# A change to a kernel

A Trainium2 kernel in raw Bass. Each change is traced through the code before it is run; then its result is given, and at the end why.

## The inputs

From the reference program:

~~~python
D_MODEL = 1024
BATCH = 1
SEQ = 2048
DEPTH = 2
CHUNK = 64
D_MIX = D_MODEL
HEAD_DIM = 64
ATT_WIDTH = D_MIX // 2
ATT_HEADS = ATT_WIDTH // HEAD_DIM
ATT_KV_HEADS = ATT_HEADS // 4
ATT_GROUP = ATT_HEADS // ATT_KV_HEADS
KV_WIDTH = ATT_KV_HEADS * HEAD_DIM
WINDOW = 128
WINDOW_CHUNKS = WINDOW // CHUNK
POOL_WIDTH = D_MIX // 4
POOL_WINDOWS = (2, 4, 8, 16)
POOL_GROUPS = len(POOL_WINDOWS)
POOL_GROUP_DIM = POOL_WIDTH // POOL_GROUPS
RET_WIDTH = D_MIX // 4
RET_HEADS = RET_WIDTH // HEAD_DIM
ROPE_BASE = 10000.0
IN_SIZES = (ATT_WIDTH, KV_WIDTH, KV_WIDTH, POOL_WIDTH, RET_WIDTH, RET_WIDTH, RET_WIDTH, RET_WIDTH)
D_IN = sum(IN_SIZES)
IN_SPLITS = [int(s) for s in np.cumsum(IN_SIZES)[:-1]]
N_EXPERTS = 32
N_EXPERT_GROUPS = 8
EXPERTS_PER_GROUP = N_EXPERTS // N_EXPERT_GROUPS
TOP_K = 2
D_EXPERT = D_MODEL // 2
EPS = 1e-6
kernel_name = "hybrid_swa_pool_retention_grouped_moe"
_drawn_inputs = setup_inputs
def setup_inputs(seed: int = 0) -> dict:
    key = jax.random.key(seed)
    ks = jax.random.split(key, 16)
    f32 = jnp.float32
    n = lambda k, shape, sc: jax.random.normal(k, shape, f32) * sc
    return {
        "x": n(ks[0], (BATCH, SEQ, D_MODEL), 1.0),
        "norm_mix": 1.0 + n(ks[1], (DEPTH, D_MODEL), 0.1),
        "w_in": n(ks[2], (DEPTH, D_MODEL, D_IN), D_MODEL ** -0.5),
        "q_norm": 1.0 + n(ks[3], (DEPTH, HEAD_DIM), 0.1),
        "k_norm": 1.0 + n(ks[4], (DEPTH, HEAD_DIM), 0.1),
        "sinks": n(ks[5], (DEPTH, ATT_HEADS), 0.5),
        "pool_w": n(ks[6], (DEPTH, POOL_GROUPS, POOL_GROUP_DIM, POOL_GROUP_DIM), POOL_GROUP_DIM ** -0.5),
        "pool_scale": 1.0 + n(ks[7], (DEPTH, POOL_WIDTH), 0.1),
        "w_out": n(ks[8], (DEPTH, D_MIX, D_MODEL), 0.5 * D_MIX ** -0.5),
        "norm_ffn": 1.0 + n(ks[9], (DEPTH, D_MODEL), 0.1),
        "router_w": n(ks[10], (D_MODEL, N_EXPERTS), D_MODEL ** -0.5),
        "router_b": n(ks[11], (N_EXPERTS,), 0.01),
        "w_gate": n(ks[12], (DEPTH, N_EXPERTS, D_MODEL, D_EXPERT), D_MODEL ** -0.5),
        "w_up": n(ks[13], (DEPTH, N_EXPERTS, D_MODEL, D_EXPERT), D_MODEL ** -0.5),
        "w_down": n(ks[14], (DEPTH, N_EXPERTS, D_EXPERT, D_MODEL), 0.5 * D_EXPERT ** -0.5),
    }
def setup_inputs(seed=0):
    import zlib
    import numpy as np
    out = dict(_drawn_inputs(seed))
    spreads = {}
    factors = {'sinks': 6.636}
    for name, (base, spread) in spreads.items():
        noise = np.random.default_rng([zlib.crc32(name.encode()), seed]).standard_normal(out[name].shape)
        drawn = base * np.exp(spread * noise) if base else spread * noise
        out[name] = __import__('jax').numpy.asarray(drawn.astype(out[name].dtype))
    for name, factor in factors.items():
        out[name] = (out[name] * factor).astype(out[name].dtype)
    return out
~~~

## The kernel

This version passes the check below. Parts that the changes do not touch are left out, as marked.

~~~python
from contextlib import ExitStack
import numpy as np
import concourse.bass as bass
from concourse import mybir
P = 128
SEQ, D, DEPTH = 2048, 1024, 2
TILES = SEQ // P
DC = D // P
DIN = 2048
HD = 64
QW, KVW, UW, RW = 512, 128, 256, 256
Q0, K0, V0 = 0, QW, QW + KVW
U0 = V0 + KVW
RQ0 = U0 + UW
RV0, RG0 = RQ0 + 2 * RW, RQ0 + 3 * RW
NE, DE = 32, 512
FC = DE // P
NT = 168
WIDTHS = (NT,) * 6 + (160,) * 2 + (155,) * 2 + (150,) * 3 + (140,) * 3 + (135,) * 8 + (P,) * 8
GROUPS = tuple(-(-w // 32) for w in WIDTHS)
TURN_GROUPS = sum(GROUPS)
LANE_GROUPS = tuple(sum(GROUPS[b::2]) for b in range(2))
GMAX = max(GROUPS)
PIECE = D // 4
ROUNDS = -(-SEQ // NT)
STRIDE = ROUNDS * NT
PADS = 512
EPS = 1e-6
BIG = 1e30
FIRST = 4096
ARENA = 25016
WINDOWS = (2, 4, 8, 16)
F32 = mybir.dt.float32
I32 = mybir.dt.int32
U32 = mybir.dt.uint32
ALU = mybir.AluOpType
ACT = mybir.ActivationFunctionType
X = mybir.AxisListType.X
CONSTS = {}
# ... lines 40 to 46 left out
NCONST = _at
def constant_arrays():
    c = np.zeros((P, NCONST), np.float64)
    def put(name, a):
        at, n = CONSTS[name]
        c[:, at:at + n] = np.asarray(a, np.float64).reshape(P, n)
# ... lines 53 to 72 left out
    put("rev8", np.tile(8 - np.arange(8), (P, 1)))
    put("rev32", np.tile(32 - np.arange(32), (P, 1)))
    put("slot0", np.tile(STRIDE * np.arange(NE), (P, 1)))
    put("thr", np.tile(np.arange(ROUNDS), (P, 1)))
    put("keys", np.tile(32 - np.arange(32) + FIRST * 32 * (np.arange(32) == 0), (P, 1)))
    put("place32", np.tile(np.arange(32), (P, 1)))
    put("per_width", np.tile(1.0 / np.array(WIDTHS), (P, 1)))
    put("offset", np.tile((1.015 + FIRST * (np.arange(32) == 0)) / np.array(WIDTHS), (P, 1)))
    put("token", i)
    put("quarter", np.tile(i // 32, (1, GMAX)))
# ... lines 83 to 85 left out
    at = (np.arange(SEQ) % P + 1)[:, None]
    scale = np.concatenate([gamma[None] ** at, gamma[None] ** -at * HD ** -0.5], 1)
# ... lines 88 to 90 left out
    return {"consts": c.astype(np.float32), "rot": rot.reshape(SEQ, 512).astype(np.float32),
            "pads": pads}
def by_quarters(a, axis):
    n = a.ndim - axis - 1
    a = a.reshape(a.shape[:axis] + (4, DC, 32) + a.shape[axis + 1:])
    return a.swapaxes(axis + 1, axis + 2).reshape(a.shape[:axis] + (D,) + a.shape[a.ndim - n:])
def by_chunks(a):
    return a.reshape(a.shape[:-1] + (4, DC, 32)).swapaxes(-3, -2).reshape(a.shape)
# ... lines 99 to 112 left out
def program(nc, x, small, w_in, w_out, w_gate, w_up, w_down, consts_d, rot_d, pads_d, out):
    hrows = nc.dram_tensor("hrows", (SEQ + PADS, D), F32).ap()
    table = nc.dram_tensor("table", (NE * STRIDE, 2), I32).ap()
    hpieces, opieces = (t.rearrange("t (a c) -> (t a) c", a=4) for t in (hrows, out))
    with ExitStack() as ctx:
        def sb(name, cols, dt=F32):
            return ctx.enter_context(nc.sbuf_tensor(name, [P, cols], dt))
        def sem(name):
            return ctx.enter_context(nc.semaphore(name))
        bank = [ctx.enter_context(nc.psum_tensor(f"bank{i}", [P, 512], F32)) for i in range(8)]
        bA, bB, bC, bD, bE, bF, bIP0, bIP1 = bank
        bIP = [bIP0, bIP1]
        cst = sb("cst", NCONST)
        def const(name, p0=0, p1=P):
            at, n = CONSTS[name]
            return cst[p0:p1, at:at + n]
        ident, before, ones, causal = (const(n) for n in ("ident", "before", "ones", "causal"))
        pool_cur = const("pool_cur").rearrange("p (g n) -> p g n", g=4)
        pool_first = const("pool_first").rearrange("p (g n) -> p g n", g=4)
        pool_prev = const("pool_prev").rearrange("p (g n) -> p g n", g=4)
        wts = sb("wts", 24576)
        win = wts[:, 0:16384].rearrange("p (n d c) -> p n d c", n=4, d=DC)
        wout = wts[:, 16384:24576].rearrange("p (d c) -> p d c", d=DC)
        wexp = wts[:, :].rearrange("p (b g n) -> p b g n", b=2, g=3)
        par = sb("par", 2 * DC + 2 + 8 + 256 + 2 + 256 + 32 + DC)
        gmix8, gffn = par[:, 0:8], par[:, 8:16]
        qg, kg, sink = par[:, 16:17], par[:, 17:18], par[:, 18:26]
        pw = par[:, 26:282].rearrange("p (j e) -> p j e", j=2)
        pscale = par[:, 282:284]
        rw = par[:, 284:540].rearrange("p (d e) -> p d e", d=DC)
        rb = par[:, 540:572]
        gffn8 = par[:, 572:580]
        qgs = sb("qgs", 1)
        base = sb("base", 32)
        rounds = sb("rounds", 1, I32)
        tab = sb("tab", NE * GMAX * 2, I32)[:, :].rearrange("p (i g c) -> p i g c", i=NE, g=GMAX)
        quarter = sb("quarter", GMAX, I32)
        order = sb("order", 32, I32)
        stat = sb("stat", 64)
        rf = [stat[:, 62 + k:63 + k] for k in range(2)]
        newton = sb("newton", 48)
        tok = sb("tok", 2)
        arena = sb("arena", ARENA)
        used = {"mix": 0, "moe": 0}
        def part(phase, n):
            at = used[phase]
            used[phase] = at + n
            assert used[phase] <= ARENA, used
            return arena[:, at:at + n]
        xf, xq = part("mix", D), part("mix", D)
        xr = [part("mix", D) for _ in range(2)]
# ... lines 164 to 189 left out
        r32, oh1, oh2, pick, slots, junk = (part("mix", 32) for _ in range(6))
        g2, g2n = part("mix", 16).rearrange("p (g k) -> p g k", g=8), part("mix", 16).rearrange("p (g k) -> p g k", g=8)
        g8 = [part("mix", 8) for _ in range(6)]
        slotf = part("mix", 2)
        sloti = [sb(f"sloti{b}", 2, I32) for b in range(2)]
        pay = [sb(f"pay{b}", 4, I32) for b in range(2)]
        xg, ysb = ([part("moe", GMAX * PIECE) for _ in range(2)] for _ in range(2))
        xT_all = [part("moe", DC * 32 * GMAX) for _ in range(2)]
        sgm_all, hTm_all = (part("moe", FC * NT) for _ in range(2))
        piece = part("moe", NE * GMAX).bitcast(I32).rearrange("p (i g) -> p i g", i=NE)
        consts_full, pad_rows = sem("consts_full"), sem("pad_rows")
        par_full, wout_full = sem("par_full"), sem("wout_full")
        win_full = [sem(f"win_full{n}") for n in range(4)]
        xr_full, rt_full = ([sem(f"{n}_full{b}") for b in range(2)] for n in ("xr", "rt"))
        xf_full, xq_full, xq_turned = sem("xf_full"), sem("xq_full"), sem("xq_turned")
        x_stored, h_stored, table_clear = sem("x_stored"), sem("h_stored"), sem("table_clear")
        w_full = [[sem(f"w_full{g}{b}") for b in range(2)] for g in range(3)]
        tab_full = [sem(f"tab_full{b}") for b in range(2)]
        slots_written, added = sem("slots_written"), sem("added")
        gathered = [sem(f"gathered{b}") for b in range(2)]
        sumsq_f, rf_ready, hT_ready = sem("sumsq_f"), sem("rf_ready"), sem("hT_ready")
        proj_psum, proj_ready = sem("proj_psum"), sem("proj_ready")
        qk_ready, rope_ready, pe_qkrT = sem("qk_ready"), sem("rope_ready"), sem("pe_qkrT")
        qkT_ready, rT_ready, pe_scores = sem("qkT_ready"), sem("rT_ready"), sem("pe_scores")
        neg_max, exp_done, probs_ready = sem("neg_max"), sem("exp_done"), sem("probs_ready")
        inner_ready, pe_h2T, h2T_ready, pe_router = sem("inner_ready"), sem("pe_h2T"), sem("h2T_ready"), sem("pe_router")
        pe_ykv, kvd_read, ysq_ready, z_ready = sem("pe_ykv"), sem("kvd_read"), sem("ysq_ready"), sem("z_ready")
        exp_gate, silu_ready, yc_ready = sem("exp_gate"), sem("silu_ready"), sem("yc_ready")
        pe_pT, pT_ready, pe_lin, pool_ready = sem("pe_pT"), sem("pT_ready"), sem("pe_lin"), sem("pool_ready")
        pe_ycT, ycT_ready, pe_pv, attn_ready = sem("pe_ycT"), sem("ycT_ready"), sem("pe_pv"), sem("attn_ready")
# ... lines 220 to 229 left out
        x_turned, xT_ready = sem("x_turned"), sem("xT_ready")
        y_turned, y_scaled = sem("y_turned"), sem("y_scaled")
# ... lines 232 to 234 left out
        def gu_at(f, k, w):
            n = 2 * f + k
            return (bC, bD, bE)[n // 3][:, (n % 3) * w:(n % 3) * w + w]
        def at_width(tile, w):
            n = tile.shape[1] // NT
            return tile[:, 0:n * w].rearrange("p (n w) -> p n w", w=w)
        def xT_at(b, w):
            return xT_all[b].rearrange("p (n w) -> p n w", n=DC)[:, :, 0:w]
        def windows(tile, at, n, stride, w):
            g = -(-w // 32)
            step = w // g
            first = tile[:, at:at + 32]
            return bass.AP(first.tensor, first.offset, [first.ap[0], [stride, n], [step, g], [1, 32]])
        def groups_to(i):
            return sum(GROUPS[:i])
        def lane_groups_to(i):
            return sum(GROUPS[i % 2:i + 1:2])
        def wait_alone(e, s, value):
            e.wait_ge(s, value)
            e.sem_inc(passed, 1)
        def steps(e, run):
            run(0, 0, True, False, False)
            run(1, 1, True, True, False)
            with e.Fori(0, (TILES - 4) // 2) as i:
                run(i * 2 + 2, 0, True, True, True)
                run(i * 2 + 3, 1, True, True, True)
            run(TILES - 2, 0, True, True, True)
            run(TILES - 1, 1, True, True, True)
            run(TILES, 0, False, True, True)
            run(TILES + 1, 1, False, False, True)
        def has_next(s):
            return not isinstance(s, int) or s < TILES - 1
        def experts(run):
            for i in range(NE):
                run(i, i // 2, i % 2, WIDTHS[i])
        def half_count(l, s, b):
            if isinstance(s, int):
                return l * (TILES // 2 * 16) + (s // 2 + 1) * 16
            return l * (TILES // 2 * 16) + s * 8 + (16 if b == 0 else 8)
        def read_rounds(e, l):
            wait_alone(e, rounds_ready, l + 1)
            return e.value_load(rounds[0:1, 0:1], min_val=1, max_val=ROUNDS)
        def rows(t):
            return bass.ds(t * P, P)
        @block.sync
        def _(e):
# ... lines 281 to 283 left out
            with e.Fori(0, DEPTH) as l:
                h0 = e.snap(halves)
                def load_x(dst, full, t):
                    with e.If(l == 0):
                        e.dma_start(dst, x[rows(t), :]).then_inc(full, 16)
                    with e.Else():
                        e.dma_start(dst, out[rows(t), :]).then_inc(full, 16)
                def load_par():
                    e.dma_start(par[:, :], small[bass.ds(l, 1)].rearrange("o p n -> p (o n)")).then_inc(par_full, 16)
                def load_pieces(t):
                    with e.If(l == 0):
                        for a in range(4):
                            e.dma_start(xq[32 * a:32 * a + 32, :].rearrange("p (g c) -> p g c", g=4),
                                        x[rows(t), PIECE * a:PIECE * a + PIECE].rearrange("(g s) c -> s g c", g=4)).then_inc(xq_full, 16)
                    with e.Else():
                        for a in range(4):
                            e.dma_start(xq[32 * a:32 * a + 32, :].rearrange("p (g c) -> p g c", g=4),
                                        out[rows(t), PIECE * a:PIECE * a + PIECE].rearrange("(g s) c -> s g c", g=4)).then_inc(xq_full, 16)
                with e.If(l == 0):
                    load_pieces(0)
# ... lines 304 to 315 left out
                def rest():
                    e.dma_start(win[:, 3], w_in[bass.ds(l, 1), :, 1536:2048].rearrange(
                        "o (p d) c -> p (o d) c", p=P)).then_inc(win_full[3], 16)
                    e.dma_start(wout[:, :, :], w_out[bass.ds(l, 1)].rearrange(
                        "o (d p) c -> p (o d) c", p=P)).then_inc(wout_full, 16)
                    with e.If(l == 0):
                        wait_alone(e, x_adds, 1)
                        for k in range(PADS // P):
                            e.dma_start(hrows[SEQ + k * P:SEQ + (k + 1) * P, :], h2n).then_inc(pad_rows, 16)
                            e.dma_start(out[SEQ + k * P:SEQ + (k + 1) * P, :], h2n).then_inc(pad_rows, 16)
                    e.dma_start(table.rearrange("(p n) k -> p (n k)", p=P),
                                pads_d.rearrange("(p n) k -> p (n k)", p=P)).then_inc(table_clear, 16)
                def step(s, b, front, back, tail):
                    t0 = l * TILES + s
                    if tail:
                        wait_alone(e, h2n_ready, t0 - 1)
                        e.dma_start(hrows[rows(s - 2), :], h2n).then_inc(h_stored, 16)
                    if isinstance(s, int) and s == TILES:
                        wait_alone(e, proj_psum, (l + 1) * TILES * 4)
# ... lines 335 to 350 left out
                    if back:
                        wait_alone(e, x_new, t0 * 2)
                        e.dma_start(out[rows(s - 1), :], xr[1 - b]).then_inc(x_stored, 16)
                def load_weights(i, b, n=None):
                    for g in range(2):
                        for k, w in enumerate((w_gate, w_up)):
                            src = w[bass.ds(l, 1), bass.ds(i, 1), :, :].rearrange("o u (p d) f -> p (o u d) f", d=DC)
                            e.dma_start(wexp[:, b, g, k * 2048:(k + 1) * 2048].rearrange("p (d f) -> p d f", d=4),
                                        src[:, 4 * g:4 * g + 4, :]).then_inc(w_full[g][b], 16)
                    if n is not None:
                        wait_alone(e, down_done, n + 1)
                    for k in range(2):
                        src = w_down[bass.ds(l, 1), bass.ds(i, 1), k * 256:(k + 1) * 256, :]
                        e.dma_start(wexp[:, b, 2, k * 2048:(k + 1) * 2048].rearrange("p (f c) -> p f c", f=2),
                                    src.rearrange("o u (f p) c -> p (o u f) c", p=P)).then_inc(w_full[2][b], 16)
                steps(e, step)
                R = read_rounds(e, l)
                wait_alone(e, slots_written, (l + 1) * TILES * 32)
                with e.Fori(0, R) as r:
                    h = e.snap(halves)
                    wait_alone(e, x_adds, h * 2 + 1)
                    def expert(i, half, b, w):
                        n = h * 2 + i
                        index = i if i == 0 else e.value_load(order[0:1, i:i + 1], min_val=0, max_val=NE - 1)
                        slot = e.snap(index * STRIDE + r * w)
                        wait_alone(e, gu_done, n * 2 + 2)
                        g = GROUPS[i]
                        for a in range(4):
                            e.dma_start(tab[32 * a:32 * a + w // g, i, 0:g, :], table[bass.ds(slot, w), :].rearrange(
                                "(g s) c -> s g c", g=g)).then_inc(tab_full[b], 16)
                        if i == 0:
                            with e.If(r > 0):
                                wait_alone(e, down_done, n + 1)
                                load_weights(i, b)
                            wait_alone(e, x_turned, h * 2 + 1)
                        else:
                            load_weights(index, b, n)
                    experts(expert)
                    e.reg_add(halves, halves, NE // 2)
            wait_alone(e, x_adds, e.snap(halves) * 2 + 1)
            e.wait_ge(x_stored, DEPTH * TILES * 16)
            e.wait_ge(h_stored, DEPTH * TILES * 16)
# ... lines 393 to 395 left out
        def _(e):
            e.memset(h2n, 0.0)
            for k in range(2):
                e.memset(v0w[k], 0.0)
                e.memset(upv[k], 0.0)
            e.memset(kTr, 0.0)
            e.drain().then_inc(x_adds, 1)
            e.wait_ge(consts_full, 16)
            e.memset(tab, 0)
            e.tensor_copy(quarter[:, :], const("quarter"))
            e.drain()
            e.tensor_copy(tab[:, :, :, 0], const("spare").unsqueeze(1).to_broadcast([P, NE, GMAX]))
            e.drain()
            halves = e.alloc_register("pool_halves")
            e.reg_mov(halves, 0)
            turns = e.alloc_register("pool_turns")
            e.reg_mov(turns, 0)
            with e.Fori(0, DEPTH) as l:
                def step(s, b, front, back, tail):
# ... lines 415 to 447 left out
                    if tail:
                        wait_alone(e, slots_ready, t0 - 1)
                        for k in range(2):
                            e.indirect_dma_start(
                                table, bass.IndirectOffsetOnAxis(ap=sloti[b][:, k:k + 1].bitcast(U32), axis=0),
                                pay[b][:, 2 * k:2 * k + 2], None).then_inc(slots_written, 16)
                        wait_alone(e, slots_written, (t0 - 1) * 32)
                        e.nop().then_inc(slots_free, 1)
                steps(e, step)
                R = read_rounds(e, l)
                wait_alone(e, h_stored, (l + 1) * TILES * 16)
                wait_alone(e, x_stored, (l + 1) * TILES * 16)
                e.wait_ge(pad_rows, PADS // P * 32)
                with e.Fori(0, R):
                    h = e.snap(halves)
                    turn = e.snap(turns)
                    def gather(i, b, w):
                        wait_alone(e, tab_full[b], h * 64 + (i // 2 + 1) * 64)
                        e.tensor_tensor(piece[:, i, 0:GROUPS[i]], tab[:, i, 0:GROUPS[i], 0], quarter[:, 0:GROUPS[i]], ALU.add)
                        e.drain()
                        if i >= 2:
                            wait_alone(e, x_turned, h * 2 + i - 1)
                        for g in range(GROUPS[i]):
                            e.indirect_dma_start(xg[b][:, g * PIECE:(g + 1) * PIECE], None, hpieces, bass.IndirectOffsetOnAxis(
                                ap=piece[:, i, g:g + 1].bitcast(U32), axis=0)).then_inc(gathered[b], 16)
                    def add(i, b, w):
                        for g in range(GROUPS[i]):
                            wait_alone(e, y_scaled, turn * TURN_GROUPS + groups_to(i) + g + 1)
                            e.indirect_dma_start(opieces, bass.IndirectOffsetOnAxis(
                                ap=piece[:, i, g:g + 1].bitcast(U32), axis=0), ysb[b][:, g * PIECE:(g + 1) * PIECE], None,
                                compute_op=ALU.add).then_inc(added, 16)
                        wait_alone(e, added, (turn * TURN_GROUPS + groups_to(i + 1)) * 16)
                        e.nop().then_inc(x_adds, 1)
                    def expert(i, half, b, w):
                        gather(i, b, w)
                        if i >= 2:
                            add(i - 2, b, WIDTHS[i - 2])
                    experts(expert)
                    for i in (NE - 2, NE - 1):
                        add(i, i % 2, WIDTHS[i])
                    e.reg_add(halves, halves, NE // 2)
                    e.reg_add(turns, turns, 1)
        @block.scalar
        def _(e):
# ... lines 492 to 496 left out
            with e.Fori(0, DEPTH) as l:
                e.wait_ge(par_full, (l + 1) * 16)
                def sumsq_front(s, b):
                    e.wait_ge(xf_full, (l * TILES + s + 1) * 16)
                    a(squares, xf, ACT.Square, accum_out=stat[:, 0:1]).then_inc(sumsq_f, 1)
                sumsq_front(0, 0)
                def step(s, b, front, back, tail):
                    t0 = l * TILES + s
                    o = 1 - b
                    if back:
# ... lines 507 to 510 left out
                        a(kTr[:, :, :, o], bD[:, 0:256].rearrange("p (g c n) -> p g c n", g=2, c=2), ACT.Copy,
                          scale=kg).then_inc(qkT_ready, 1)
                        e.wait_ge(proj_ready, t0 * 4)
                        a(eg, proj[o][:, RG0:RG0 + RW], ACT.Exp, scale=-1.0).then_inc(exp_gate, 1)
                    if front:
                        if has_next(s):
# ... lines 517 to 519 left out
                        e.wait_ge(proj_psum, t0 * 4 + 1)
                        a(proj[b][:, 0:512], bIP0[:, :], ACT.Copy, scale=rf[b]).then_inc(proj_ready, 1)
                    if back:
                        e.wait_ge(neg_max, t0)
# ... lines 524 to 529 left out
                    if front:
                        e.wait_ge(proj_psum, t0 * 4 + 2)
                        a(proj[b][:, 512:1024], bIP1[:, :], ACT.Copy, scale=rf[b]).then_inc(proj_ready, 1)
                    if tail:
                        e.wait_ge(pe_parts, t0 - 1)
                        a(logits4, bA[:, 0:P], ACT.Copy).then_inc(parts_read, 1)
                        e.wait_ge(h2n_ready, t0 - 1)
                        e.wait_ge(pe_router, t0 - 1)
                        a(es, bA[:, 256:288], ACT.Exp, scale=stat[:, 1:2]).then_inc(exp_router, 1)
                    if back:
                        e.wait_ge(pe_ykv, t0)
# ... lines 541 to 543 left out
                    if front:
                        e.wait_ge(proj_psum, t0 * 4 + 3)
                        a(proj[b][:, 1024:1536], bIP0[:, :], ACT.Copy, scale=rf[b]).then_inc(proj_ready, 1)
                    if back:
                        e.wait_ge(pe_pT, t0)
# ... lines 549 to 552 left out
                        for j in range(2):
                            a(mixT[:, 4 + j], bB[:, j * P:(j + 1) * P], ACT.Copy, scale=pscale[:, j:j + 1])
                        e.drain().then_inc(pool_ready, 1)
                    if front:
                        e.wait_ge(proj_psum, t0 * 4 + 4)
                        a(proj[b][:, 1536:2048], bIP1[:, :], ACT.Copy, scale=rf[b]).then_inc(proj_ready, 1)
                    if back:
                        e.wait_ge(pe_pv, t0)
                        a(mixT[:, 0:4].rearrange("p j n -> p (j n)"), bF[:, :], ACT.Copy).then_inc(attn_ready, 1)
                        e.wait_ge(x_new, t0 * 2)
                        a(squares, xr[o], ACT.Square, accum_out=stat[:, 4:5]).then_inc(sumsq_2, 1)
                steps(e, step)
                R = read_rounds(e, l)
                with e.Fori(0, R):
                    h = e.snap(halves)
                    turn = e.snap(turns)
                    def y_scale(i, b):
                        e.wait_ge(y_turned, h * 2 + i + 2)
                        for g in range(GROUPS[i]):
                            y = ysb[b][:, g * PIECE:(g + 1) * PIECE]
                            a(y, y, ACT.Copy, scale=tab[:, i, g, 1:2].bitcast(F32)).then_inc(y_scaled, 1)
                    def expert(i, half, b, w):
                        n = h * 2 + i
                        sgm = at_width(sgm_all, w)
                        if i > 0:
                            y_scale(i - 1, 1 - b)
                        e.wait_ge(gu_done, n * 2 + 5)
                        a(sgm[:, 0:2], bC[:, 0:3 * w].rearrange("p (k n) -> p k n", n=w)[:, 0::2], ACT.Silu).then_inc(silu_done, 1)
                        a(sgm[:, 2], gu_at(2, 0, w), ACT.Silu).then_inc(silu_done, 1)
                        e.wait_ge(gu_done, n * 2 + 6)
                        a(sgm[:, 3], gu_at(3, 0, w), ACT.Silu).then_inc(silu_done, 1)
                    experts(expert)
                    y_scale(NE - 1, 1)
                    e.reg_add(halves, halves, NE // 2)
                    e.reg_add(turns, turns, 1)
        @block.vector
        def _(e):
# ... lines 590 to 593 left out
            e.nop().then_inc(down_done, 2)
            e.nop().then_inc(y_turned, 1)
            halves = e.alloc_register("dve_halves")
            e.reg_mov(halves, 0)
            turns = e.alloc_register("dve_turns")
            e.reg_mov(turns, 0)
            def rstd(dst, src, n):
                w = dst.shape[1]
                val, y, t = newton[:, 0:w], newton[:, 16:16 + w], newton[:, 32:32 + w]
# ... lines 603 to 608 left out
                for k in range(3):
# ... lines 610 to 614 left out
                    e.drain()
            def bc(ap, shape):
                return ap.to_broadcast(shape)
            def norm_front(l, s, b):
                e.wait_ge(sumsq_f, l * TILES + s + 1)
                rstd(rf[b], stat[:, 0:1], D)
                e.nop().then_inc(rf_ready, 1)
            e.wait_ge(consts_full, 16)
            with e.Fori(0, DEPTH) as l:
# ... lines 624 to 628 left out
                def xT_of(s):
                    e.wait_ge(xq_full, (l * TILES + s + 1) * 64)
                    v.transpose(xT.rearrange("p d (g n) -> p g d n", g=4), xq)
                    e.drain().then_inc(xq_turned, 1)
                def hT_of(s):
                    v.tensor_tensor(hT, xT, bc(gmix8.unsqueeze(2), [P, DC, P]), ALU.mult).then_inc(hT_ready, 1)
                e.wait_ge(x_adds, e.snap(halves) * 2 + 1)
                xT_of(0)
                hT_of(0)
                norm_front(l, 0, 0)
                def norm_2(s, o):
                    t0 = l * TILES + s
                    e.wait_ge(sumsq_2, t0)
                    rstd(stat[:, 5:6], stat[:, 4:5], D)
                    v.tensor_scalar(stat[:, 1:2], stat[:, 5:6], -1.0, None, ALU.mult)
                    if isinstance(s, int) and s == 1:
                        e.wait_ge(pad_rows, PADS // P * 32)
                    else:
                        e.wait_ge(h_stored, (t0 - 1) * 16)
                    v.tensor_scalar(h2n, xr[o], stat[:, 5:6], None, ALU.mult).then_inc(h2n_ready, 1)
                def step(s, b, front, back, tail):
                    t0 = l * TILES + s
# ... lines 651 to 682 left out
                    if back:
# ... lines 684 to 694 left out
                        v.tensor_tensor(pr.rearrange("p a g n -> p (a g) n"), pr.rearrange("p a g n -> p (a g) n"),
                                        bc(stat[:, 24:32].unsqueeze(2), [P, 8, P]), ALU.mult).then_inc(probs_ready, 1)
                    if front and has_next(s):
                        norm_front(l, s + 1, o)
# ... lines 699 to 750 left out
                def first_of(vals, width, top, hot, rev):
                    v.tensor_reduce(top, vals, X, ALU.max)
                    e.drain()
                    v.scalar_tensor_tensor(out=r32[:, 0:width], in0=vals, scalar=top, in1=rev, op0=ALU.is_equal, op1=ALU.mult)
                    e.drain()
                    v.tensor_reduce(top, r32[:, 0:width], X, ALU.max)
                    e.drain()
                    v.tensor_scalar(hot, rev, top, None, ALU.is_equal)
                    e.drain()
# ... lines 760 to 841 left out
                e.drain()
                v.tensor_scalar(junk[:, 0:ROUNDS], const("thr"), count[:, 0:1], None, ALU.is_lt)
                e.drain()
                v.tensor_reduce(count[:, 1:2], junk[:, 0:ROUNDS], X, ALU.add)
                e.drain()
                v.tensor_copy(rounds[:, :], count[:, 1:2]).then_inc(rounds_ready, 1)
                R = read_rounds(e, l)
                with e.Fori(0, R):
                    h = e.snap(halves)
                    turn = e.snap(turns)
                    def x_in(i, n, b, w):
                        xT = xT_at(b, w)
                        e.wait_ge(gathered[b], (turn * LANE_GROUPS[b] + lane_groups_to(i)) * 16)
                        if i >= 2:
                            e.wait_ge(gu_done, n * 2 + 2)
                        step = w // GROUPS[i]
                        for g in range(GROUPS[i]):
                            x_piece = xg[b][:, g * PIECE:(g + 1) * PIECE]
                            v.transpose(windows(xT_all[b], g * step, DC, 32 * GMAX, 32), x_piece)
                            e.drain()
                        e.nop().then_inc(x_turned, 1)
                        v.tensor_tensor(xT, xT, bc(gffn8.unsqueeze(2), [P, DC, w]), ALU.mult).then_inc(xT_ready, 1)
                    def y_turn(i, n, b, w):
                        e.wait_ge(down_done, n + 3)
                        if i >= 2:
                            e.wait_ge(x_adds, n)
                        g = GROUPS[i]
                        for k, bk in enumerate((bF, bIP0, bIP1)):
                            m = 3 if k < 2 else 2
                            y = ysb[b][:, 0:g * PIECE].rearrange("p (g d r) -> p d g r", g=g, d=DC)
                            v.transpose(y[:, 3 * k:3 * k + m], windows(bk, 0, m, w, w))
                        e.drain().then_inc(y_turned, 1)
                    x_in(0, h * 2, 0, WIDTHS[0])
                    def expert(i, half, b, w):
                        n = h * 2 + i
                        sgm, hTm = at_width(sgm_all, w), at_width(hTm_all, w)
                        if i >= 1:
                            y_turn(i - 1, n - 1, 1 - b, WIDTHS[i - 1])
                        if i < NE - 1:
                            x_in(i + 1, n + 1, 1 - b, WIDTHS[i + 1])
                        e.wait_ge(silu_done, n * 3 + 1)
                        v.tensor_tensor(hTm[:, 0], sgm[:, 0], gu_at(0, 1, w), ALU.mult).then_inc(hid_ready, 1)
                        e.wait_ge(silu_done, n * 3 + 2)
                        v.tensor_tensor(hTm[:, 1:3], sgm[:, 1:3], bD[:, 0:3 * w].rearrange("p (k n) -> p k n", n=w)[:, 0::2],
                                        ALU.mult).then_inc(hid_ready, 1)
                        e.wait_ge(silu_done, n * 3 + 3)
                        v.tensor_tensor(hTm[:, 3], sgm[:, 3], gu_at(3, 1, w), ALU.mult).then_inc(hid_ready, 1)
                    experts(expert)
                    y_turn(NE - 1, h * 2 + NE - 1, 1, WIDTHS[-1])
                    e.reg_add(halves, halves, NE // 2)
                    e.reg_add(turns, turns, 1)
        @block.tensor
        def _(e):
            halves = e.alloc_register("pe_halves")
            e.reg_mov(halves, 0)
            mm = nc.tensor.matmul
            def tr(dst, src, m=P):
                return nc.tensor.transpose(dst, src, ident[0:m, 0:m])
            e.wait_ge(consts_full, 16)
            with e.Fori(0, DEPTH) as l:
                e.wait_ge(y_turned, e.snap(halves) * 2 + 1)
                e.wait_ge(par_full, (l + 1) * 16)
                def step(s, b, front, back, tail):
                    t0 = l * TILES + s
                    o = 1 - b
                    first = isinstance(s, int) and s == 1
                    def chunk(n, part=(0, DC)):
                        if not front:
                            return
                        if part[0] == 0:
                            if n == 0:
# ... lines 913 to 922 left out
                    def y_at(a, j):
                        return (bE, bF)[a][:, 256 + 64 * j:320 + 64 * j]
                    def rank(t0):
                        e.wait_ge(picks_ready, t0 - 1)
                        mm(bE[:, 384:416], before, pick, start=True, stop=True)
                        mm(bE[:, 416:448], ones, pick, start=True, stop=True).then_inc(pe_rank, 1)
                    if not front:
                        e.wait_ge(rank_read, t0 - 1)
# ... lines 931 to 987 left out
                    if tail:
                        e.wait_ge(parts_read, t0 - 1)
                        mm(bA[:, 256:288], logits4, const("fold"), start=True, stop=True).then_inc(pe_router, 1)
                    if back:
                        u = proj[o][:, U0:U0 + UW]
# ... lines 993 to 1046 left out
                    if back:
                        e.wait_ge(wout_full, (l + 1) * 16)
                        e.wait_ge(pool_ready, t0)
                        for k in range(2):
                            if front:
                                e.wait_ge(proj_ready, t0 * 4 + 3 + k)
                            elif k == 0:
                                e.wait_ge(x_new, (t0 - 2) * 2 + 2)
                            for n, d in enumerate((4, 5, 0, 1, 2, 3, 6, 7)):
                                if n == 2 and k == 0:
                                    e.wait_ge(attn_ready, t0)
                                if n == 6 and k == 0:
                                    e.wait_ge(ycT_ready, t0)
                                i = mm(bIP[k][:, :], mixT[:, d], wout[:, d, 512 * k:512 * k + 512], start=(n == 0), stop=(n == DC - 1))
                            i.then_inc(pe_oproj, 1)
                            if k == 0 and tail:
                                rank(t0)
                steps(e, step)
                e.wait_ge(keys_ready, l + 1)
                mm(bB[:, 0:64], ones, hot_keys[:, :], start=True, stop=True).then_inc(pe_order, 1)
                R = read_rounds(e, l)
                e.wait_ge(x_new, (l + 1) * TILES * 2)
                wait_alone(e, rank_read, (l + 1) * TILES + 1)
                with e.Fori(0, R):
                    h = e.snap(halves)
                    def hidden(b, f, k, d, w):
                        xT = xT_at(b, w)
                        lhs = wexp[:, b, d // 4, k * 2048 + d % 4 * 512 + f * P:k * 2048 + d % 4 * 512 + f * P + P]
                        start = d == 0 and k == 0 and f != 1
                        return mm(gu_at(f, k, w), lhs, xT[:, d, 0:w], start=start, stop=(d == DC - 1), skip_group_check=True)
                    def expert(i, half, b, w):
                        n = h * 2 + i
                        hTm = at_width(hTm_all, w)
                        e.wait_ge(xT_ready, n + 1)
                        wait_alone(e, w_full[0][b], (h + half + 1) * 32)
                        for d in range(4):
                            for k in range(2):
                                for f in range(FC):
                                    hidden(b, f, k, d, w)
                        wait_alone(e, w_full[1][b], (h + half + 1) * 32)
                        for f in range(FC):
                            for k in range(2):
                                for d in range(4, DC):
                                    j = hidden(b, f, k, d, w)
                            if f >= 2:
                                j.then_inc(gu_done, 1)
                        e.wait_ge(y_turned, n + 1)
                        wait_alone(e, w_full[2][b], (h + half + 1) * 32)
                        for f in range(FC):
                            if f != 2:
                                wait_alone(e, hid_ready, n * 3 + (1, 2, 2, 3)[f])
                            for d in range(DC):
                                lhs = wexp[:, b, 2, f * D + d * P:f * D + d * P + P]
                                dst = (bF, bIP0, bIP1)[d // 3][:, (d % 3) * w:(d % 3) * w + w]
                                j = mm(dst, lhs, hTm[:, f, 0:w], start=(f == 0 and d % 3 == 0), stop=(f == FC - 1), skip_group_check=True)
                        j.then_inc(down_done, 1)
                    experts(expert)
                    e.reg_add(halves, halves, NE // 2)
_SMALL = ["norm_mix", "norm_ffn", "q_norm", "k_norm", "sinks", "pool_w", "pool_scale", "router_w", "router_b"]
def kernel(**inputs):
    import concourse.bacc as bacc
    from concourse.bass_utils import run_bass_kernel_spmd
    nc = bacc.Bacc("TRN2", target_bir_lowering=False, num_devices=1)
    inputs = {name: np.ascontiguousarray(a) for name, a in inputs.items()}
    arrays = {"x": inputs["x"].reshape(SEQ, D), "small": small_parameters(*(inputs[n] for n in _SMALL))}
    arrays["w_in"], arrays["w_out"] = by_quarters(inputs["w_in"], 1), inputs["w_out"]
    arrays.update((name, by_quarters(inputs[name], 2)) for name in ("w_gate", "w_up"))
    arrays["w_down"] = by_chunks(inputs["w_down"])
    arrays.update(constant_arrays())
    arrays = {f"in_{name}": a for name, a in arrays.items()}
    args = [nc.dram_tensor(name, a.shape, mybir.dt.from_np(a.dtype), kind="ExternalInput").ap()
            for name, a in arrays.items()]
    out = nc.dram_tensor("out", (SEQ + PADS, D), F32, kind="ExternalOutput").ap()
    program(nc, *args, out)
    r = run_bass_kernel_spmd(nc, [arrays], core_ids=[0]).results[0]["out"]
    return r[:SEQ].reshape(1, SEQ, D)
~~~

## The check

Each version is built for the chip and then run in the instruction-level simulator with its race detector on. The run must end, and the outputs must be finite and agree with the reference within bounds. A version can fail by a data race, a semaphore race, a deadlock, NaN or inf, wrong values, a read of memory that it has not written, or a refusal by the build. The simulator fills memory that was never written with NaN and refuses most reads of bytes that still belong to an earlier tile.

## Change 1, to the kernel above

~~~diff
--- before.py
+++ after.py
@@ -19,7 +19,9 @@
 WIDTHS = (NT,) * 6 + (160,) * 2 + (155,) * 2 + (150,) * 3 + (140,) * 3 + (135,) * 8 + (P,) * 8
 GROUPS = tuple(-(-w // 32) for w in WIDTHS)
 TURN_GROUPS = sum(GROUPS)
-LANE_GROUPS = tuple(sum(GROUPS[b::2]) for b in range(2))
+GATHERS = (0,) + GROUPS[1:]
+LANE_GATHERS = tuple(sum(GATHERS[b::2]) for b in range(2))
+REST = WIDTHS[0] - P
 GMAX = max(GROUPS)
 PIECE = D // 4
 ROUNDS = -(-SEQ // NT)
@@ -147,6 +149,8 @@
         rounds = sb("rounds", 1, I32)
         tab = sb("tab", NE * GMAX * 2, I32)[:, :].rearrange("p (i g c) -> p i g c", i=NE, g=GMAX)
         quarter = sb("quarter", GMAX, I32)
+        tab0 = sb("tab0", 4, I32)[:, :].rearrange("p (k c) -> p k c", k=2)
+        row0 = sb("row0", 2, I32)
         order = sb("order", 32, I32)
         stat = sb("stat", 64)
         rf = [stat[:, 62 + k:63 + k] for k in range(2)]
@@ -196,6 +200,7 @@
         xg, ysb = ([part("moe", GMAX * PIECE) for _ in range(2)] for _ in range(2))
         xT_all = [part("moe", DC * 32 * GMAX) for _ in range(2)]
         sgm_all, hTm_all = (part("moe", FC * NT) for _ in range(2))
+        rows0 = [xg[0][:, 0:D], ysb[0][0:REST, 0:D]]
         piece = part("moe", NE * GMAX).bitcast(I32).rearrange("p (i g) -> p i g", i=NE)
         consts_full, pad_rows = sem("consts_full"), sem("pad_rows")
         par_full, wout_full = sem("par_full"), sem("wout_full")
@@ -207,6 +212,8 @@
         tab_full = [sem(f"tab_full{b}") for b in range(2)]
         slots_written, added = sem("slots_written"), sem("added")
         gathered = [sem(f"gathered{b}") for b in range(2)]
+        tab0_in, rows0_in = sem("tab0_in"), [sem(f"rows0_in{k}") for k in range(2)]
+        pe_rows0, xT_part = sem("pe_rows0"), sem("xT_part")
         sumsq_f, rf_ready, hT_ready = sem("sumsq_f"), sem("rf_ready"), sem("hT_ready")
         proj_psum, proj_ready = sem("proj_psum"), sem("proj_ready")
         qk_ready, rope_ready, pe_qkrT = sem("qk_ready"), sem("rope_ready"), sem("pe_qkrT")
@@ -247,8 +254,8 @@
             return bass.AP(first.tensor, first.offset, [first.ap[0], [stride, n], [step, g], [1, 32]])
         def groups_to(i):
             return sum(GROUPS[:i])
-        def lane_groups_to(i):
-            return sum(GROUPS[i % 2:i + 1:2])
+        def lane_gathers_to(i):
+            return sum(GATHERS[i % 2:i + 1:2])
         def wait_alone(e, s, value):
             e.wait_ge(s, value)
             e.sem_inc(passed, 1)
@@ -375,6 +382,9 @@
                         slot = e.snap(index * STRIDE + r * w)
                         wait_alone(e, gu_done, n * 2 + 2)
                         g = GROUPS[i]
+                        if i == 0:
+                            e.dma_start(tab0[:, 0], table[bass.ds(slot, P), :]).then_inc(tab0_in, 16)
+                            e.dma_start(tab0[0:REST, 1], table[bass.ds(slot + P, REST), :]).then_inc(tab0_in, 16)
                         for a in range(4):
                             e.dma_start(tab[32 * a:32 * a + w // g, i, 0:g, :], table[bass.ds(slot, w), :].rearrange(
                                 "(g s) c -> s g c", g=g)).then_inc(tab_full[b], 16)
@@ -402,6 +412,7 @@
             e.drain().then_inc(x_adds, 1)
             e.wait_ge(consts_full, 16)
             e.memset(tab, 0)
+            e.memset(tab0, 0)
             e.tensor_copy(quarter[:, :], const("quarter"))
             e.drain()
             e.tensor_copy(tab[:, :, :, 0], const("spare").unsqueeze(1).to_broadcast([P, NE, GMAX]))
@@ -461,13 +472,22 @@
                 with e.Fori(0, R):
                     h = e.snap(halves)
                     turn = e.snap(turns)
+                    def gather_rows(turn):
+                        wait_alone(e, tab0_in, turn * 32 + 32)
+                        e.tensor_scalar(row0[:, :], tab0[:, :, 0], 0.25, None, ALU.mult)
+                        e.drain()
+                        for k, n in enumerate((P, REST)):
+                            e.indirect_dma_start(rows0[k], None, hrows, bass.IndirectOffsetOnAxis(
+                                ap=row0[0:n, k:k + 1].bitcast(U32), axis=0)).then_inc(rows0_in[k], 16)
                     def gather(i, b, w):
+                        if i == 0:
+                            gather_rows(turn)
                         wait_alone(e, tab_full[b], h * 64 + (i // 2 + 1) * 64)
                         e.tensor_tensor(piece[:, i, 0:GROUPS[i]], tab[:, i, 0:GROUPS[i], 0], quarter[:, 0:GROUPS[i]], ALU.add)
                         e.drain()
                         if i >= 2:
                             wait_alone(e, x_turned, h * 2 + i - 1)
-                        for g in range(GROUPS[i]):
+                        for g in range(GATHERS[i]):
                             e.indirect_dma_start(xg[b][:, g * PIECE:(g + 1) * PIECE], None, hpieces, bass.IndirectOffsetOnAxis(
                                 ap=piece[:, i, g:g + 1].bitcast(U32), axis=0)).then_inc(gathered[b], 16)
                     def add(i, b, w):
@@ -566,6 +586,11 @@
                 with e.Fori(0, R):
                     h = e.snap(halves)
                     turn = e.snap(turns)
+                    w0 = WIDTHS[0]
+                    e.wait_ge(pe_rows0, turn + 1)
+                    for d in range(4, DC):
+                        a(xT_at(0, w0)[:, d, 0:P], bB[:, (d - 4) * P:(d - 3) * P], ACT.Copy, scale=gffn8[:, d:d + 1])
+                    e.drain().then_inc(xT_part, 1)
                     def y_scale(i, b):
                         e.wait_ge(y_turned, h * 2 + i + 2)
                         for g in range(GROUPS[i]):
@@ -851,7 +876,7 @@
                     turn = e.snap(turns)
                     def x_in(i, n, b, w):
                         xT = xT_at(b, w)
-                        e.wait_ge(gathered[b], (turn * LANE_GROUPS[b] + lane_groups_to(i)) * 16)
+                        e.wait_ge(gathered[b], (turn * LANE_GATHERS[b] + lane_gathers_to(i)) * 16)
                         if i >= 2:
                             e.wait_ge(gu_done, n * 2 + 2)
                         step = w // GROUPS[i]
@@ -871,7 +896,13 @@
                             y = ysb[b][:, 0:g * PIECE].rearrange("p (g d r) -> p d g r", g=g, d=DC)
                             v.transpose(y[:, 3 * k:3 * k + m], windows(bk, 0, m, w, w))
                         e.drain().then_inc(y_turned, 1)
-                    x_in(0, h * 2, 0, WIDTHS[0])
+                    xT0 = xT_at(0, WIDTHS[0])
+                    e.wait_ge(pe_rows0, turn + 1)
+                    v.tensor_tensor(xT0[:, 0:4, 0:P], bA[:, :].rearrange("p (d n) -> p d n", d=4),
+                                    bc(gffn8[:, 0:4].unsqueeze(2), [P, 4, P]), ALU.mult)
+                    v.tensor_tensor(xT0[:, :, P:], bF[:, 0:DC * REST].rearrange("p (d n) -> p d n", d=DC),
+                                    bc(gffn8.unsqueeze(2), [P, DC, REST]), ALU.mult).then_inc(xT_ready, 1)
+                    e.drain().then_inc(x_turned, 1)
                     def expert(i, half, b, w):
                         n = h * 2 + i
                         sgm, hTm = at_width(sgm_all, w), at_width(hTm_all, w)
@@ -894,6 +925,8 @@
         def _(e):
             halves = e.alloc_register("pe_halves")
             e.reg_mov(halves, 0)
+            turns = e.alloc_register("pe_turns")
+            e.reg_mov(turns, 0)
             mm = nc.tensor.matmul
             def tr(dst, src, m=P):
                 return nc.tensor.transpose(dst, src, ident[0:m, 0:m])
@@ -1069,6 +1102,16 @@
                 wait_alone(e, rank_read, (l + 1) * TILES + 1)
                 with e.Fori(0, R):
                     h = e.snap(halves)
+                    turn = e.snap(turns)
+                    e.wait_ge(y_turned, h * 2 + 1)
+                    for k, n in enumerate((P, REST)):
+                        e.wait_ge(rows0_in[k], turn * 16 + 16)
+                        for d in range(DC):
+                            dst = (bA, bB)[d // 4][:, d % 4 * P:d % 4 * P + P] if k == 0 else bF[:, d * REST:(d + 1) * REST]
+                            for a in range(4):
+                                at = a * PIECE + d * 32
+                                j = mm(dst[32 * a:32 * a + 32], rows0[k][:, at:at + 32], ident[0:n, 0:n], start=True, stop=True)
+                    j.then_inc(pe_rows0, 1)
                     def hidden(b, f, k, d, w):
                         xT = xT_at(b, w)
                         lhs = wexp[:, b, d // 4, k * 2048 + d % 4 * 512 + f * P:k * 2048 + d % 4 * 512 + f * P + P]
@@ -1078,6 +1121,8 @@
                         n = h * 2 + i
                         hTm = at_width(hTm_all, w)
                         e.wait_ge(xT_ready, n + 1)
+                        if i == 0:
+                            wait_alone(e, xT_part, turn + 1)
                         wait_alone(e, w_full[0][b], (h + half + 1) * 32)
                         for d in range(4):
                             for k in range(2):
@@ -1102,6 +1147,7 @@
                         j.then_inc(down_done, 1)
                     experts(expert)
                     e.reg_add(halves, halves, NE // 2)
+                    e.reg_add(turns, turns, 1)
 _SMALL = ["norm_mix", "norm_ffn", "q_norm", "k_norm", "sinks", "pool_w", "pool_scale", "router_w", "router_b"]
 def kernel(**inputs):
     import concourse.bacc as bacc
~~~

### Trace

1. Hunks in order.
 - Constants: GATHERS zeroes expert 0's count; LANE_GATHERS replaces LANE_GROUPS; REST = 168 - 128 = 40.
 - Tiles: tab0 [128,2,2] and row0 [128,2], both int32.
 - Aliases: rows0 = xg[0] columns 0:1024, and ysb[0] partitions 0:40, columns 0:1024.
 - Semaphores: tab0_in, rows0_in[0..1], pe_rows0, xT_part. lane_gathers_to replaces lane_groups_to.
 - Sync: two table loads into tab0 for expert 0.
 - Pool: memset of tab0; gather_rows; range(GATHERS[i]).
 - Scalar: four copies bB → xT_all[0], then xT_part.
 - Vector: gathered target; bA and bF → xT_all[0] in place of x_in(0).
 - PE: a turns register, 64 matmuls into bA, bB, bF, and the wait on xT_part.

2. Counts. With GMAX = 6, expert 0 issues no piece gathers, and lane_gathers_to(0) = 0. For expert 2 in turn 0 the target is GATHERS[0]+GATHERS[2] = 6, times 16 = 96, and Pool issues exactly six there. In turn 1 the base is LANE_GATHERS[0], the per-turn issue count. Lane 1 is unchanged. The old names have no printed user left. Counts agree.

3. tab0. `e.memset(tab0, 0)` stands before the drain that already follows the tab memset. Sync writes tab0 only after `slots_written` reaches its total, which Pool's later DMAs raise, so the memset is ordered first. Two loads give 32 per turn; Pool waits `turn * 32 + 32`: 32, then 64. Only the full total is waited for, so sharing one semaphore is harmless. Overwriting in the next turn follows sync's wait on `x_adds, h*2+1`, which needs all 32 adds of the turn. The second load covers partitions 0:40 only, but the rest holds the memset's zeros.

4. Are the row numbers right? `piece = tab + quarter` indexes hpieces, four pieces per row, so the table holds 4 × row. `tensor_scalar(row0, tab0[:,:,0], 0.25)` computes in fp32; 4 × 2559 is far below 2^24 and the quotient is whole. Pad entries address rows from SEQ on, which the existing `pad_rows` wait covers. A drain separates row0's write from the indirect DMAs. The rows DMA takes 128 and 40 indices into hrows, whose row is D = 1024, equal to the destination width. row0's rewrite next turn comes after the old DMAs, through rows0_in, pe_rows0, x_turned and the adds. The indices hold.

5. Who else holds the bytes of rows0? In the arena xg is 0:3072 and ysb[0] 3072:4608, so rows0[1] covers 3072:4096, which is mix's xr[1]. The last tile's rows sit in xr[1]: they are stored by `x_stored`, squared under sumsq_2, and read for h2n, which leads to `h_stored`. Pool waits for every h_stored and x_stored before the turn loop. rows0[0] covers 0:1024, xf, consumed long before. In a later turn, ysb[0] was read by expert 30's adds, and Pool waited on `added`; xg[0] was read by Vector before y_scaled of later experts. y_turn(0) writes ysb[0] only after pe_rows0. gather(2) writes xg[0] after `x_turned, h*2+1`, which is now raised after pe_rows0, hence after PE's reads. Closed in both directions.

6. Layout. The old path placed h[token, 256a + 32d + j] at partition 32a+j, chunk d. New: `at = a * PIECE + d * 32`, stationary rows0[:, at:at+32], moving identity, output partitions 32a:32a+32. For a=0,d=0: columns 0..31 to partitions 0..31. For a=2,d=5: columns 672..703 to partitions 64..95. For a=3,d=7: columns 992..1023 to 96..127. This matches. For k=1, K=40, tokens 128..167, bF columns d*40, ending at 320 of 512. bA and bB hold four chunks of 128 each, one full bank.

7. PE legality. Output starts 0/32/64/96 with M=32 are column tiles; the Trainium skill's TensorE page gives those four starts. Operands start at partition 0. Each matmul has start=True, and its clear touches only written bits, not data, per the Trainium skill's PSUM page; nothing accumulates across these groups, so neighbours survive. All row positions start at 0, so no two row tiles meet in one bank.

8. Banks. Last users before PE's writes: bB's hot_keys product is read by Vector before it publishes rounds (sync needs `order` after read_rounds); bA's router reads feed the picks before rounds; bF was read by attention or by y_turn(31), covered by `y_turned, h*2+1` (1, then 33). Afterwards Vector reads bA and bF, Scalar reads bB, all after pe_rows0, attached to the last matmul. Down writes bF only after xT_ready. Vector and Scalar are on different banks. No conflict.

9. xT_all[0]. Scalar writes chunks 4–7, tokens 0:128; Vector writes chunks 0–3 for 0:128 and all chunks for 128:168: a disjoint cover of [8,168]. Reads from the previous turn by PE precede pe_rows0, as matmuls complete in program order. PE waits for both xT_ready and xT_part (turn+1, one per turn). Scalar drains its four copies. gffn8 is already loaded by par.

10. Is Vector's first product covered? The increment is on the second `tensor_tensor`; no drain stands between it and the first. Neither reads the other's output. PE waits for completion of the second, and the Trainium skill calls the Vector queue strict FIFO and says a next op does not start until the pipe empties, save for cases not held. That the first write, four chunks of 128, has landed when the later 320-element op completes is therefore the natural reading. It remains the weakest ordering; the drain follows only for x_turned.

11. Deadlock? Sync loads tab0 before its wait on x_turned; Pool → PE → Vector and Scalar → x_turned → sync. PE's wait on `y_turned, h*2+1` needs nothing from this turn. Vector's wait on pe_rows0 needs nothing from Vector in this turn. No cycle. Registers: PE's turns is initialised once and incremented after each turn, as on the other engines.

12. Space: 24 bytes per partition are added; the left-out NCONST prevents a total, and the growth is small.

13. Forecast: no certain fault was found. The riskiest access is PE's read of the first Vector product under an increment on the second, closed by in-order completion; next is the column tile at partition 96, closed by the listed starts. A pass is expected.

Verdict before the run: it passes the check (chance of passing: 77 in 100).

### Result

The version failed with a semaphore race.

~~~text
SemaphoreRace: SP (I-762) increments semaphore 124:tab_full0 from 64 to 80 and is not ordered after Pool (I-2684)'s wait for it >= 64, which can be met by SP (I-670) (incremented it to 16), SP (I-671) (incremented it to 32), SP (I-672) (incremented it to 48), SP (I-673) (incremented it to 64) and also by SP (I-671) (incremented it to 32), SP (I-672) (incremented it to 48), SP (I-673) (incremented it to 64) and this update: on hardware the wait may pass after either.
~~~

## Trying a fix

SP raises tab_full0 from 64 to 80, likely expert 2's first `tab` load, unordered after Pool's wait for 64 before expert 0's `piece`. The counted loads raise separately, so 48 of theirs plus the new 16 could pass the wait early. Formerly that wait preceded expert 0's piece gathers, which led through `gathered[0]` to x_turned, on which sync waits before expert 1. With GATHERS[0] = 0 nothing after the wait feeds x_turned, and `gather_rows(turn)` stands before it. Scalar's read of `tab[:, 0]` in y_scale(0) lost the same ordering. A repair can put the wait ahead of something that x_turned needs. Calling gather_rows after it does so through rows0_in and pe_rows0, with no new semaphore. Other printed experts keep their gathers behind their waits.

~~~diff
--- before.py
+++ after.py
@@ -481,7 +481,7 @@
                                 ap=row0[0:n, k:k + 1].bitcast(U32), axis=0)).then_inc(rows0_in[k], 16)
                     def gather(i, b, w):
+                        wait_alone(e, tab_full[b], h * 64 + (i // 2 + 1) * 64)
                         if i == 0:
                             gather_rows(turn)
-                        wait_alone(e, tab_full[b], h * 64 + (i // 2 + 1) * 64)
                         e.tensor_tensor(piece[:, i, 0:GROUPS[i]], tab[:, i, 0:GROUPS[i], 0], quarter[:, 0:GROUPS[i]], ALU.add)
                         e.drain()
~~~

Pool's wait now precedes the row gathers, so it precedes pe_rows0, x_turned and every later load of tab_full0; y_scale(0) is ordered too. No count or space changes. Sync issues tab0's and tab's loads without a wait between them, so no deadlock arises. What remains is a fault hidden by this one, such as PE's read of Vector's first product under the second's increment; norm_2's scaling of h2n signals its earlier stat write in the same manner, so that looks accepted. Chance of passing: 85 in 100.

The patched version passed the check.

The pass confirms that calling `gather_rows` behind the `tab_full` wait closes the race; it was not run on a chip. It is a cure: expert 0's `x_turned` needs that wait again. It gives up the row gathers' freedom from `tab`'s loads; a semaphore of expert 0's own would keep it. "Scalar's read of `tab[:, 0]` in y_scale(0) lost the same ordering" is false: Vector runs `x_in(1)`, behind Pool's later gathers, before `y_turn(0)`.

## Why change 1 failed

For a wait like this one, for at least a count of DMA increments, an uncounted increment is safe only when it is ordered after the wait or after the increments that the wait counted; this is settled from the tools' source. Before the change sync's wait on `x_turned` and expert 2's wait on `gu_done` both lay behind Vector's `gathered[0]` wait, so behind Pool's. The change put both behind `gather_rows`, which waits only for `tab0_in`, so expert 2's increment was ordered after neither.

A chip could be harmed: the Trainium skill's DMA page reports stale data from one trn2 test program in which a wait could pass on the increments of a later DMA in flight. Stale `tab` would put wrong rows in `piece` for the adds.

The trace in hindsight. No step visited Pool's `wait_alone(e, tab_full[b], h * 64 + (i // 2 + 1) * 64)`, an unchanged line. Step 2 recounted `gathered`, and step 3 tested only `tab0_in` for sharing. Step 11 wrote the new chain "Pool → PE → Vector and Scalar → x_turned → sync" but asked only about cycles, not which old order had been lost. The order of the two calls in `gather` and the empty `range(GATHERS[i])` for expert 0 showed it.

Step 10 leans on the pipe emptying, which the VectorE page says is "**not** a data-visibility fence". It supports start order, not landed data. Step 8 lets `y_turned, h*2+1` cover attention's reads of bF, but at 1 that count is only Vector's opening nop; PE's wait on `attn_ready` covers Scalar's copy out of bF. The patched version keeps those two products and passes, so step 13 named the wrong access as the riskiest.

To carry over. When a change takes one item's data off an old load, gather and compute chain, find every wait on the old chain's semaphores and check what now holds the next increment of the same semaphore behind that wait, or behind the increments that the wait counts.
